# Tidying of the constant table, the stage driver and the entry point of the hybrid attention and MoE step kernel

A Trainium2 kernel in raw Bass, reviewed for correctness before it was run.

## The reference

~~~python
import math
import functools
import jax
import jax.numpy as jnp
from jax import lax
import numpy as np
D_MODEL = 1024
BATCH = 1
SEQ = 1024
DEPTH = 1
DEC_BATCH = 8
DEC_SEQ = 1
PAST_LEN = 8192
PAGE_SIZE = 128
EPS = 1e-6
Q_BLOCK = 128
MLA_HEADS = 8
MLA_NOPE = 64
MLA_ROPE = 32
MLA_V = 64
Q_LORA = 256
KV_LORA = 128
ROPE_BASE = 10000.0
MLA_SCALE = (MLA_NOPE + MLA_ROPE) ** -0.5
DSA_HEADS = 8
DSA_HEAD_DIM = 64
DSA_SCALE = DSA_HEAD_DIM ** -0.5
IDX_HEADS = 8
IDX_DIM = 64
IDX_TOPK_MAX = 256
REL_BUCKETS = 32
REL_MAX_DIST = 128
N_EXPERTS = 64
TOP_K = 6
N_GROUPS = 8
TOPK_GROUPS = 4
D_EXPERT = 256
D_SHARED = 256
ROUTED_SCALE = 2.5
EXPERT_BLOCK = 128
MLA_OUT = MLA_HEADS * MLA_V
DSA_OUT = DSA_HEADS * DSA_HEAD_DIM
MIX_WIDTH = MLA_OUT + DSA_OUT
IN_SIZES = (Q_LORA, KV_LORA, MLA_ROPE, DSA_OUT, DSA_OUT, DSA_OUT, IDX_HEADS * IDX_DIM, IDX_DIM, IDX_HEADS)
D_IN = Q_LORA + KV_LORA + MLA_ROPE + 3 * DSA_OUT + IDX_HEADS * IDX_DIM + IDX_DIM + IDX_HEADS
kernel_name = 'hymba_mla_dsa_moe_adaln_step'
def rms_norm(x, g):
    xf = x.astype(jnp.float32)
    y = xf * lax.rsqrt(jnp.mean(xf * xf, axis=-1, keepdims=True) + EPS)
    return (y * g.astype(jnp.float32)).astype(x.dtype)
def adaln(c, w_ada, b_ada):
    mod = (jax.nn.silu(c) @ w_ada + b_ada)[:, None, :]
    return jnp.split(mod, 6, axis=-1)
def rope(x, pos):
    half = x.shape[-1] // 2
    inv = ROPE_BASE ** (-jnp.arange(half, dtype=jnp.float32) / half)
    ang = pos.astype(jnp.float32)[..., None] * inv
    cos, sin = jnp.cos(ang), jnp.sin(ang)
    x1 = x[..., :half].astype(jnp.float32)
    x2 = x[..., half:].astype(jnp.float32)
    return jnp.concatenate([x1 * cos - x2 * sin, x2 * cos + x1 * sin], axis=-1).astype(x.dtype)
def t5_bucket(dist):
    exact = REL_BUCKETS // 2
    d = jnp.maximum(dist, 0)
    logd = jnp.log(jnp.maximum(d, 1).astype(jnp.float32) / exact) / math.log(REL_MAX_DIST / exact)
    far = jnp.minimum(exact + (logd * (REL_BUCKETS - exact)).astype(jnp.int32), REL_BUCKETS - 1)
    return jnp.where(d < exact, d, far)
def project_mixers(h, pos, w_in, g_q_lora, w_q_up, g_kv_lora, g_mla_qn, g_mla_qr, g_mla_kr, g_dsa_q, g_dsa_k):
    B, T, _ = h.shape
    q_lat, kv_lat, kr_raw, q_d, k_d, v_d, q_i, k_i, w_i = jnp.split(
        h @ w_in, np.cumsum(IN_SIZES)[:-1].tolist(), axis=-1)
    q = (rms_norm(q_lat, g_q_lora) @ w_q_up).reshape(B, T, MLA_HEADS, MLA_NOPE + MLA_ROPE)
    q_nope = rms_norm(q[..., :MLA_NOPE], g_mla_qn)
    q_rope = rope(rms_norm(q[..., MLA_NOPE:], g_mla_qr), pos[..., None])
    c_kv = rms_norm(kv_lat, g_kv_lora)
    k_rope = rope(rms_norm(kr_raw, g_mla_kr), pos)
    q_d = rms_norm(q_d.reshape(B, T, DSA_HEADS, DSA_HEAD_DIM), g_dsa_q)
    k_d = rms_norm(k_d.reshape(B, T, DSA_HEADS, DSA_HEAD_DIM), g_dsa_k)
    v_d = v_d.reshape(B, T, DSA_HEADS, DSA_HEAD_DIM)
    q_i = q_i.reshape(B, T, IDX_HEADS, IDX_DIM)
    w_i = w_i * IDX_HEADS ** -0.5
    return (q_nope, q_rope, c_kv, k_rope, q_d, k_d, v_d, q_i, k_i, w_i)
def split_kv_up(w_kv_up):
    w = w_kv_up.reshape(KV_LORA, MLA_HEADS, MLA_NOPE + MLA_V)
    return w[..., :MLA_NOPE], w[..., MLA_NOPE:]
def mla_keys(c_kv, w_uk, g_kn):
    return rms_norm(jnp.einsum('...c,chd->...hd', c_kv, w_uk), g_kn)
def mla_attend(q_nope, q_rope, k_nope, k_rope, c_kv, key_pos, q_pos, w_uv):
    s = (jnp.einsum('qhd,shd->hqs', q_nope, k_nope).astype(jnp.float32)
         + jnp.einsum('qhr,sr->hqs', q_rope, k_rope).astype(jnp.float32)) * MLA_SCALE
    s = jnp.where((key_pos[None, :] <= q_pos[:, None])[None], s, -jnp.inf)
    p = jax.nn.softmax(s, axis=-1).astype(c_kv.dtype)
    o_lat = jnp.einsum('hqs,sc->qhc', p, c_kv)
    return jnp.einsum('qhc,chv->qhv', o_lat, w_uv).reshape(q_nope.shape[0], MLA_OUT)
def indexer_select(q_idx, w_idx, k_idx, key_pos, q_pos, n_sel):
    r = jax.nn.relu(jnp.einsum('qhd,sd->qhs', q_idx, k_idx).astype(jnp.float32) * IDX_DIM ** -0.5)
    score = jnp.einsum('qh,qhs->qs', w_idx.astype(jnp.float32), r)
    causal = key_pos[None, :] <= q_pos[:, None]
    _, sel = lax.top_k(jnp.where(causal, score, -jnp.inf), n_sel)
    return sel, key_pos[sel] <= q_pos[:, None]
def dsa_attend(q, k_sel, v_sel, sel_pos, valid, q_pos, rel_bias):
    s = jnp.einsum('qhd,qkhd->hqk', q, k_sel).astype(jnp.float32) * DSA_SCALE
    bias = rel_bias[t5_bucket(q_pos[:, None] - sel_pos)].astype(jnp.float32)
    s = jnp.where(valid[None], s + jnp.transpose(bias, (2, 0, 1)), -jnp.inf)
    p = jax.nn.softmax(s, axis=-1).astype(v_sel.dtype)
    return jnp.einsum('hqk,qkhd->qhd', p, v_sel).reshape(q.shape[0], DSA_OUT)
def gather_rows(cache, pages, new, idx, past):
    p = jnp.minimum(idx, past - 1)
    old = cache[pages[p // PAGE_SIZE], p % PAGE_SIZE]
    fresh = new[jnp.clip(idx - past, 0, new.shape[0] - 1)]
    in_past = (idx < past).reshape(idx.shape + (1,) * (old.ndim - idx.ndim))
    return jnp.where(in_past, old, fresh)
def mixers_prompt(m, w_uk, w_uv, g_mla_kn, rel_bias):
    q_nope, q_rope, c_kv, k_rope, q_d, k_d, v_d, q_i, k_i, w_i = m
    B, T = c_kv.shape[:2]
    n_blocks = T // Q_BLOCK
    n_sel = min(IDX_TOPK_MAX, T // 4)
    key_pos = jnp.arange(T)
    k_nope = mla_keys(c_kv, w_uk, g_mla_kn)
    def mla_block(i):
        q0 = i * Q_BLOCK
        q_pos = q0 + jnp.arange(Q_BLOCK)
        qn = lax.dynamic_slice_in_dim(q_nope, q0, Q_BLOCK, axis=1)
        qr = lax.dynamic_slice_in_dim(q_rope, q0, Q_BLOCK, axis=1)
        return jax.vmap(mla_attend, in_axes=(0, 0, 0, 0, 0, None, None, None))(
            qn, qr, k_nope, k_rope, c_kv, key_pos, q_pos, w_uv)
    o_mla = lax.map(mla_block, jnp.arange(n_blocks))
    o_mla = jnp.moveaxis(o_mla, 0, 1).reshape(B, T, MLA_OUT)
    def dsa_block(j):
        b, i = j // n_blocks, j % n_blocks
        q0 = i * Q_BLOCK
        q_pos = q0 + jnp.arange(Q_BLOCK)
        sl = lambda a: lax.dynamic_slice_in_dim(a[b], q0, Q_BLOCK, axis=0)
        sel, valid = indexer_select(sl(q_i), sl(w_i), k_i[b], key_pos, q_pos, n_sel)
        return dsa_attend(sl(q_d), k_d[b][sel], v_d[b][sel], key_pos[sel], valid, q_pos, rel_bias)
    o_dsa = lax.map(dsa_block, jnp.arange(B * n_blocks)).reshape(B, T, DSA_OUT)
    return jnp.concatenate([o_mla, o_dsa], axis=-1)
def mixers_sample(m, cache_lat, cache_kr, cache_k, cache_v, cache_idx, page_table,
                  w_uk, w_uv, g_mla_kn, rel_bias):
    q_nope, q_rope, c_kv, k_rope, q_d, k_d, v_d, q_i, k_i, w_i = m
    T = c_kv.shape[1]
    past = page_table.shape[1] * PAGE_SIZE
    L = past + T
    key_pos = jnp.arange(L)
    q_pos = past + jnp.arange(T)
    n_sel = min(IDX_TOPK_MAX, L // 4)
    def past_rows(cache, pages):
        return cache[pages].reshape((past,) + cache.shape[2:])
    def mla_seq(args):
        qn, qr, cn, krn, pages = args
        lat = jnp.concatenate([past_rows(cache_lat, pages), cn], axis=0)
        kr = jnp.concatenate([past_rows(cache_kr, pages), krn], axis=0)
        return mla_attend(qn, qr, mla_keys(lat, w_uk, g_mla_kn), kr, lat, key_pos, q_pos, w_uv)
    o_mla = lax.map(mla_seq, (q_nope, q_rope, c_kv, k_rope, page_table))
    def dsa_seq(qd, kd, vd, qi, ki, wi, pages):
        keys_idx = jnp.concatenate([past_rows(cache_idx, pages), ki], axis=0)
        sel, valid = indexer_select(qi, wi, keys_idx, key_pos, q_pos, n_sel)
        k_sel = gather_rows(cache_k, pages, kd, sel, past)
        v_sel = gather_rows(cache_v, pages, vd, sel, past)
        return dsa_attend(qd, k_sel, v_sel, sel, valid, q_pos, rel_bias)
    o_dsa = jax.vmap(dsa_seq)(q_d, k_d, v_d, q_i, k_i, w_i, page_table)
    return jnp.concatenate([o_mla, o_dsa], axis=-1)
def swiglu(x, w_gu, w_down):
    g, u = jnp.split(x @ w_gu, 2, axis=-1)
    return (jax.nn.silu(g) * u) @ w_down
def routed_experts(x, eidx, gate, w_e_gu, w_e_down):
    N, D = x.shape
    A = N * TOP_K
    blk = int(min(EXPERT_BLOCK, max(8, A // N_EXPERTS)))
    flat_e = eidx.reshape(-1)
    order = jnp.argsort(flat_e)
    e_sorted = flat_e[order]
    counts = jnp.zeros((N_EXPERTS,), jnp.int32).at[flat_e].add(1)
    start = jnp.cumsum(counts) - counts
    padded = (counts + blk - 1) // blk * blk
    pad_end = jnp.cumsum(padded)
    slot = (pad_end - padded)[e_sorted] + jnp.arange(A) - start[e_sorted]
    n_blocks = -(-(A + N_EXPERTS * (blk - 1)) // blk)
    n_slots = n_blocks * blk
    slot_token = jnp.full((n_slots,), N, jnp.int32).at[slot].set((order // TOP_K).astype(jnp.int32))
    slot_gate = jnp.zeros((n_slots,), x.dtype).at[slot].set(gate.reshape(-1)[order])
    block_expert = jnp.minimum(
        jnp.searchsorted(pad_end, jnp.arange(n_blocks) * blk, side='right'), N_EXPERTS - 1)
    x_pad = jnp.concatenate([x, jnp.zeros((1, D), x.dtype)], axis=0)
    xb = x_pad[slot_token].reshape(n_blocks, blk, D)
    yb = lax.map(lambda a: swiglu(a[0], w_e_gu[a[1]], w_e_down[a[1]]), (xb, block_expert))
    y = jnp.zeros((N + 1, D), x.dtype).at[slot_token].add(yb.reshape(n_slots, D) * slot_gate[:, None])
    return y[:N]
def moe(h, w_router, b_router, w_e_gu, w_e_down, w_s_gu, w_s_down):
    B, T, D = h.shape
    xt = h.reshape(B * T, D)
    N = xt.shape[0]
    scores = jax.nn.sigmoid((xt @ w_router).astype(jnp.float32))
    biased = scores + b_router.astype(jnp.float32)
    grp_score = lax.top_k(biased.reshape(N, N_GROUPS, N_EXPERTS // N_GROUPS), 2)[0].sum(-1)
    _, top_g = lax.top_k(grp_score, TOPK_GROUPS)
    gmask = jnp.any(top_g[..., None] == jnp.arange(N_GROUPS), axis=1)
    masked = jnp.where(jnp.repeat(gmask, N_EXPERTS // N_GROUPS, axis=1), biased, -jnp.inf)
    _, eidx = lax.top_k(masked, TOP_K)
    w = jnp.take_along_axis(scores, eidx, axis=1)
    w = w / jnp.sum(w, axis=-1, keepdims=True) * ROUTED_SCALE
    routed = routed_experts(xt, eidx, w.astype(xt.dtype), w_e_gu, w_e_down)
    return (routed + swiglu(xt, w_s_gu, w_s_down)).reshape(B, T, D)
def setup_inputs(seed: int = 0) -> dict:
    key = jax.random.key(seed)
    ks = iter(jax.random.split(key, 48))
    nrm = lambda shape, scale=1.0: jax.random.normal(next(ks), shape, jnp.float32) * scale
    gain = lambda shape: 1.0 + 0.05 * jax.random.normal(next(ks), shape, jnp.float32)
    n_pages = PAST_LEN // PAGE_SIZE
    n_used = DEC_BATCH * n_pages
    n_pool = n_used + max(1, n_used // 4)
    pool = lambda *tail: nrm((DEPTH, n_pool, PAGE_SIZE) + tail)
    return {
        'x_prompt': nrm((BATCH, SEQ, D_MODEL)),
        'x_sample': nrm((DEC_BATCH, DEC_SEQ, D_MODEL)),
        'cache_mla_latent': pool(KV_LORA),
        'cache_mla_krope': pool(MLA_ROPE),
        'cache_dsa_k': pool(DSA_HEADS, DSA_HEAD_DIM),
        'cache_dsa_v': pool(DSA_HEADS, DSA_HEAD_DIM),
        'cache_idx_k': pool(IDX_DIM),
        'page_table': jax.random.permutation(next(ks), n_pool)[:n_used].reshape(DEC_BATCH, n_pages).astype(jnp.int32),
        'c_prompt': nrm((BATCH, D_MODEL)),
        'c_sample': nrm((DEC_BATCH, D_MODEL)),
        'rel_bias': nrm((REL_BUCKETS, DSA_HEADS), 0.5),
        'w_ada': nrm((DEPTH, D_MODEL, 6 * D_MODEL), 0.5 * D_MODEL ** -0.5),
        'b_ada': nrm((DEPTH, 6 * D_MODEL), 0.02),
        'g_attn_norm': gain((DEPTH, D_MODEL)),
        'w_in': nrm((DEPTH, D_MODEL, D_IN), D_MODEL ** -0.5),
        'g_q_lora': gain((DEPTH, Q_LORA)),
        'w_q_up': nrm((DEPTH, Q_LORA, MLA_HEADS * (MLA_NOPE + MLA_ROPE)), Q_LORA ** -0.5),
        'g_kv_lora': gain((DEPTH, KV_LORA)),
        'w_kv_up': nrm((DEPTH, KV_LORA, MLA_HEADS * (MLA_NOPE + MLA_V)), KV_LORA ** -0.5),
        'g_mla_qn': gain((DEPTH, MLA_NOPE)),
        'g_mla_qr': gain((DEPTH, MLA_ROPE)),
        'g_mla_kn': gain((DEPTH, MLA_NOPE)),
        'g_mla_kr': gain((DEPTH, MLA_ROPE)),
        'g_dsa_q': gain((DEPTH, DSA_HEAD_DIM)),
        'g_dsa_k': gain((DEPTH, DSA_HEAD_DIM)),
        'w_out': nrm((DEPTH, MIX_WIDTH, D_MODEL), MIX_WIDTH ** -0.5),
        'g_ffn_norm': gain((DEPTH, D_MODEL)),
        'w_router': nrm((DEPTH, D_MODEL, N_EXPERTS), D_MODEL ** -0.5),
        'b_router': nrm((DEPTH, N_EXPERTS), 0.01),
        'w_e_gu': nrm((DEPTH, N_EXPERTS, D_MODEL, 2 * D_EXPERT), D_MODEL ** -0.5),
        'w_e_down': nrm((DEPTH, N_EXPERTS, D_EXPERT, D_MODEL), D_EXPERT ** -0.5),
        'w_s_gu': nrm((DEPTH, D_MODEL, 2 * D_SHARED), D_MODEL ** -0.5),
        'w_s_down': nrm((DEPTH, D_SHARED, D_MODEL), D_SHARED ** -0.5),
    }
def reference(x_prompt, x_sample, cache_mla_latent, cache_mla_krope, cache_dsa_k, cache_dsa_v,
              cache_idx_k, page_table, c_prompt, c_sample, rel_bias, w_ada, b_ada, g_attn_norm,
              w_in, g_q_lora, w_q_up, g_kv_lora, w_kv_up, g_mla_qn, g_mla_qr, g_mla_kn, g_mla_kr,
              g_dsa_q, g_dsa_k, w_out, g_ffn_norm, w_router, b_router, w_e_gu, w_e_down,
              w_s_gu, w_s_down):
    past = page_table.shape[1] * PAGE_SIZE
    pos_p = jnp.arange(x_prompt.shape[1])[None, :]
    pos_s = past + jnp.arange(x_sample.shape[1])[None, :]
    xp, xs = x_prompt, x_sample
    new_p, new_s = [], []
    for l in range(DEPTH):
        w_uk, w_uv = split_kv_up(w_kv_up[l])
        proj = functools.partial(
            project_mixers, w_in=w_in[l], g_q_lora=g_q_lora[l], w_q_up=w_q_up[l], g_kv_lora=g_kv_lora[l],
            g_mla_qn=g_mla_qn[l], g_mla_qr=g_mla_qr[l], g_mla_kr=g_mla_kr[l],
            g_dsa_q=g_dsa_q[l], g_dsa_k=g_dsa_k[l])
        ffn = functools.partial(
            moe, w_router=w_router[l], b_router=b_router[l], w_e_gu=w_e_gu[l], w_e_down=w_e_down[l],
            w_s_gu=w_s_gu[l], w_s_down=w_s_down[l])
        sa_p, ca_p, ga_p, sf_p, cf_p, gf_p = adaln(c_prompt, w_ada[l], b_ada[l])
        sa_s, ca_s, ga_s, sf_s, cf_s, gf_s = adaln(c_sample, w_ada[l], b_ada[l])
        mp = proj(rms_norm(xp, g_attn_norm[l]) * (1 + ca_p) + sa_p, pos_p)
        ms = proj(rms_norm(xs, g_attn_norm[l]) * (1 + ca_s) + sa_s, pos_s)
        o_p = mixers_prompt(mp, w_uk, w_uv, g_mla_kn[l], rel_bias)
        o_s = mixers_sample(ms, cache_mla_latent[l], cache_mla_krope[l], cache_dsa_k[l], cache_dsa_v[l],
                            cache_idx_k[l], page_table, w_uk, w_uv, g_mla_kn[l], rel_bias)
        xp = xp + ga_p * (o_p @ w_out[l])
        xs = xs + ga_s * (o_s @ w_out[l])
        xp = xp + gf_p * ffn(rms_norm(xp, g_ffn_norm[l]) * (1 + cf_p) + sf_p)
        xs = xs + gf_s * ffn(rms_norm(xs, g_ffn_norm[l]) * (1 + cf_s) + sf_s)
        new_p.append((mp[2], mp[3], mp[5], mp[6], mp[8]))
        new_s.append((ms[2], ms[3], ms[5], ms[6], ms[8]))
    sp = [jnp.stack(a) for a in zip(*new_p)]
    ss = [jnp.stack(a) for a in zip(*new_s)]
    return (xp, xs, sp[0], sp[1], sp[2], sp[3], sp[4], ss[0], ss[1], ss[2], ss[3], ss[4])
_drawn_inputs = setup_inputs
def setup_inputs(seed=0):
    import zlib
    import numpy as np
    out = dict(_drawn_inputs(seed))
    spreads = {}
    factors = {'cache_mla_latent': 8.0,
     'cache_mla_krope': 8.0,
     'g_q_lora': 8.0,
     'g_mla_qn': 8.0,
     'g_mla_qr': 8.0,
     'g_mla_kn': 7.918,
     'g_dsa_q': 6.49}
    for name, (base, spread) in spreads.items():
        noise = np.random.default_rng([zlib.crc32(name.encode()), seed]).standard_normal(out[name].shape)
        drawn = base * np.exp(spread * noise) if base else spread * noise
        out[name] = jnp.asarray(drawn.astype(out[name].dtype))
    for name, factor in factors.items():
        out[name] = (out[name] * factor).astype(out[name].dtype)
    return out
~~~

## The kernel before

This version passed the check below.

Parts that the change does not touch are left out, as marked.

~~~python
import math
from contextlib import ExitStack
import numpy as np
import concourse.bass as bass
from concourse import mybir
F32 = mybir.dt.float32
I32 = mybir.dt.int32
U32 = mybir.dt.uint32
BF16 = mybir.dt.bfloat16
ALU = mybir.AluOpType
ACT = mybir.ActivationFunctionType
AX = mybir.AxisListType
RMAX = bass.bass_isa.ReduceOp.max
P = 128
D = 1024
KD = D // P
SEQ, NS, PAST, PAGE = 1024, 8, 8192, 128
NT = SEQ // P
NTOK = SEQ + NS
NPG = PAST // PAGE
EPS = 1e-6
H, NOPE, ROPE, VD = 8, 64, 32, 64
QK = NOPE + ROPE
QL, KVL, IDX = 256, 128, 64
MLA_SCALE = QK ** -0.5
DSA_SCALE = 64 ** -0.5
TOPK = 256
NB_REL = 32
NE, TK, NG, TKG, DE = 64, 6, 8, 4, 256
ROUTED_SCALE = 2.5
C_Q, C_KV, C_KR = 0, 256, 384
C_QD, C_KD, C_VD, C_QI, C_KI, C_WI = 416, 928, 1440, 1952, 2464, 2528
D_IN = 2536
NEG = -3.0e38
NC9 = NS + 1
NBLK = NE + (NTOK * TK - NE) // P
NBLK += NBLK % 2
SLOTS = NBLK * P
BIGM = 1.0e9
def t5_bucket(d):
    exact = NB_REL // 2
    if d < exact:
        return max(d, 0)
    return min(exact + int(math.log(d / exact) / math.log(128 / exact) * (NB_REL - exact) + 1e-9), NB_REL - 1)
def shape_constants():
    c = {}
    i, j = np.arange(P)[:, None], np.arange(P)[None, :]
    c["ident"] = (i == j)
    c["causal"] = np.where(j <= i, 0.0, NEG)
    c["before"] = (i < j)
    c["ones"] = np.ones((P, P))
    c["same_half"] = (i // 64 == j // 64)
    c["before_half"] = (i < j) & (i // 64 == j // 64)
    c["iota"] = np.arange(P)[None, :] + np.zeros((P, 1))
    c["part"] = i
    c["page_of"] = i % 64
    c["half32"] = 16.0 * (i // 64)
    c["half_neg"] = np.where(np.stack([i[:, 0] < 64, i[:, 0] >= 64], 1), 0.0, NEG)
    c["half_one"] = np.stack([i[:, 0] < 64, i[:, 0] >= 64], 1)
    c["fresh_neg"] = np.where(i % 64 == 63, 0.0, NEG)
    dist = np.arange(384) - 127
    b = np.array([t5_bucket(int(x)) for x in dist])
    c["rel_onehot"] = np.concatenate([b[None, :] == np.arange(NB_REL)[:, None], np.zeros((P - NB_REL, 384))])
    thr = [min(x for x in range(0, 200) if t5_bucket(x) >= k) for k in range(1, NB_REL)]
    c["rel_from"] = np.array(thr)[None, :] + np.zeros((P, 1))
    c["row8"] = np.where(i == NS, 1.0, 0.0) + np.zeros((1, P))
    hb = np.zeros((P, H, 64))
    for p in range(16):
        hb[p, p % 8] = 1.0
    c["own_head"] = hb.reshape(P, 512)
    es = np.zeros((P, NS, NS))
    for p in range(16):
        for s in range(NS):
            es[p, s, s] = p < 8
    c["to_row"] = es.reshape(P, NS * NS)
    ep = np.zeros((P, NS // 2, NS))
    for p in range(16):
        for s in range(NS // 2):
            ep[p, s, 2 * s + p // 8] = 1.0
    c["to_pair"] = ep.reshape(P, NS // 2 * NS)
    c["lower8"] = np.tile((np.arange(8)[None, :] < np.arange(8)[:, None]).reshape(1, 64), (P, 1))
    c["is_token"] = np.stack([np.ones(P)] * NT + [np.arange(P) < NS], 1)
    c["bits"] = np.zeros((P, 31))
    c = {k: np.asarray(v, np.float32) for k, v in c.items()}
    c["bits"] = (np.int32(1) << np.arange(30, -1, -1, dtype=np.int32)).view(np.float32)[None, :] + np.zeros((P, 1), np.float32)
    b = np.empty((P, 31), np.int32)
    b[:] = np.int32(1) << np.arange(30, -1, -1, dtype=np.int32)
    c["bits"] = b.view(np.float32)
    at, cols = {}, []
    n = 0
    for k, v in c.items():
        at[k] = (n, v.shape[1])
        cols.append(v)
        n += v.shape[1]
    return at, np.ascontiguousarray(np.concatenate(cols, 1))
def rope_table():
    half = ROPE // 2
    inv = (np.float32(10000.0) ** (-np.arange(half, dtype=np.float32) / np.float32(half))).astype(np.float32)
    pos = np.concatenate([np.arange(SEQ), np.full(NS, PAST)]).astype(np.float32)
    a = (pos[:, None] * inv[None, :]).astype(np.float32)
    return np.concatenate([np.cos(a), np.sin(a)], 1).astype(np.float32)
CONST_AT, CONST = shape_constants()
def build(nc, T, STOP=99):
    root = ExitStack()
    with root:
        sem_cache = {}
        def sem(name):
            if name not in sem_cache:
                sem_cache[name] = nc.alloc_semaphore(name)
            return sem_cache[name]
        stage_name = [""]
        def alloc(ctx):
            def sb(name, shape, dt=F32):
                return ctx.enter_context(nc.sbuf_tensor(stage_name[0] + name, shape, dt))
            def ps(name, dt=F32):
                return ctx.enter_context(nc.psum_tensor(stage_name[0] + name, [P, 512], dt))
            return sb, ps
        sb, _ = alloc(root)
        K = sb("K", [P, CONST.shape[1]])
        G = {"K": K, "c": lambda k: K[:, CONST_AT[k][0]:CONST_AT[k][0] + CONST_AT[k][1]]}
        for n in ("Aa", "Ba", "Af", "Bf"):
            G[n] = sb(n, [P, KD, NC9])
        G["lg"] = sb("lg", [P, NT + 1, NE])
        G["gate"] = sb("gate", [P, NT + 1, TK])
        G["slot"] = sb("slot", [P, NT + 1, 8], I32)
        G["expert"] = sb("expert", [2, P], I32)
        G["nblk"] = sb("nblk", [1, 1], I32)
        G["list"] = sb("list", [P, NBLK], I32)
        stages = [stage_ada, stage_in, stage_mix]
        stages += [globals()[n] for n in STAGES]
        for n, st in enumerate(stages):
            if n < STOP:
                stage_name[0] = st.__name__[6:] + "_"
                with ExitStack() as ctx:
                    st(nc, T, G, sem, *alloc(ctx))
                nc.clear_and_free_semaphores(list(sem_cache.values()))
                nc.all_engine_barrier()
                sem_cache.clear()
STAGES = ["stage_prompt", "stage_sample", "stage_out", "stage_dispatch", "stage_shared", "stage_routed", "stage_combine"]
def serial(eng, s):
    n = [0]
    def link(ins):
        n[0] += 1
        ins.then_inc(s, 1)
        eng.wait_ge(s, n[0])
    return link
def stage_ada(nc, T, G, sem, sb, ps):
    K, c = G["K"], G["c"]
    NCH = 6 * D // 512
    cs = sb("cs", [NC9, D])
    sc = sb("sc", [NC9, D])
    cT = sb("cT", [P, KD, NC9])
    W = [sb(f"Wada{i}", [P, KD, 512]) for i in range(3)]
    mod = sb("mod", [NC9, 6 * D])
    badd = sb("badd", [NC9, 6 * D])
    gr = sb("gr", [2 * KD, P])
    gT = sb("gT", [P, 2 * KD])
    one = sb("one", [P, KD * NC9])
    pt, pg, pm = ps("pt"), ps("pg"), [ps("pm0"), ps("pm1")]
    s_k, s_c, s_w = sem("ada_const"), sem("ada_c"), [sem(f"ada_w{i}") for i in range(3)]
    s_sc, s_cT, s_cTs, s_mm, s_mod, s_out = (sem("ada_" + n) for n in ("silu", "cT", "cTs", "mm", "mod", "out"))
    s_tr, s_gt, s_v = sem("ada_tr"), sem("ada_gt"), sem("ada_v")
    with nc.Block() as block:
        @block.sync
        def _(sp):
            sp.dma_start(K[:, :], T["const"]).then_inc(s_k, 16)
            sp.dma_start(cs[0:NS, :], T["c_sample"]).then_inc(s_c, 16)
            sp.dma_start(cs[NS:NC9, :], T["c_prompt"]).then_inc(s_c, 16)
            sp.dma_start(gr[0:KD, :], T["g_attn_norm"][0].rearrange("(k p) -> k p", p=P)).then_inc(s_c, 16)
            sp.dma_start(gr[KD:2 * KD, :], T["g_ffn_norm"][0].rearrange("(k p) -> k p", p=P)).then_inc(s_c, 16)
            sp.dma_start(badd[:, :], T["b_ada"].to_broadcast([NC9, 6 * D])).then_inc(s_c, 16)
            for g in range(NCH):
                if g >= 3:
                    sp.wait_ge(s_mm, g - 2)
                sp.dma_start(W[g % 3][:, :, :], T["w_ada"][0, :, 512 * g:512 * g + 512]
                             .rearrange("(k p) n -> p k n", p=P)).then_inc(s_w[g % 3], 16)
            sp.wait_ge(s_mod, NCH)
            sp.dma_start(T["mod"], mod[:, :]).then_inc(s_out, 16)
            sp.wait_ge(s_out, 16)
        @block.scalar
        def _(act):
            act.wait_ge(s_c, 80)
            act.activation(sc[:, :], cs[:, :], ACT.Sigmoid).then_inc(s_sc, 1)
        @block.tensor
        def _(pe):
# ... lines 186 to 200 left out
            pe.wait_ge(s_gt, 2)
            for j, part in enumerate((0, 1, 3, 4)):
                for k in range(KD):
                    a = part * D + k * P
# ... lines 205 to 208 left out
        def _(dve):
# ... lines 210 to 221 left out
            dve.wait_ge(s_tr, 1)
            for j, (a, b) in enumerate((("Aa", "Ba"), ("Af", "Bf"))):
                n = KD * NC9
                link(dve.tensor_copy(G[b][:, :, :].rearrange("p k n -> p (k n)"), pg[:, 2 * j * n:(2 * j + 1) * n]))
# ... lines 226 to 233 left out
def stage_in(nc, T, G, sem, sb, ps):
# ... lines 235 to 239 left out
    pr = [sb(f"pr{i}", [P, D_IN]) for i in range(2)]
    junk, st = sb("junk", [P, D]), sb("st", [P, 4, NT + 1])
    epst = sb("epst", [P, 1])
    pt = [ps("pt0"), ps("pt1")]
    pp = [ps(f"pp{i}") for i in range(5)]
    cols = [(0, 512), (512, 1024), (1024, 1536), (1536, 2048), (2048, D_IN)]
    s_w, s_x, s_ss, s_rs, s_xn, s_t, s_h, s_p, s_e, s_o, s_eps, s_b = (
        sem("in_" + n) for n in ("w", "x", "ss", "rstd", "xn", "t", "h", "p", "evac", "out", "eps", "b"))
# ... lines 248 to 250 left out
    with nc.Block() as block:
        @block.sync
        def _(sp):
            for t, R in tiles():
# ... lines 255 to 257 left out
                if t == 0:
                    for g, (a, b) in enumerate(cols):
                        sp.dma_start(Win[:, :, a:b], T["w_in"][0, :, a:b].rearrange("(k p) n -> p k n", p=P)).then_inc(s_wc[g], 16)
        def evac(eng, t, groups):
            R = P if t < NT else NS
            for g in groups:
                a, b = cols[g]
                if t >= 2:
                    eng.wait_ge(s_os[t % 2], 16 * (t // 2))
# ... lines 267 to 272 left out
        def _(act):
            act.wait_ge(s_eps, 1)
            for t, R in tiles():
                act.wait_ge(s_xs[t % 2], 16 * (t // 2 + 1))
                if t >= 1:
                    act.wait_ge(s_rs, 2 * t)
                act.activation(junk[0:R, :], x[t % 2][0:R, :], ACT.Square, accum_out=st[0:R, 0, t:t + 1]).then_inc(s_ss, 1)
                act.wait_ge(s_ss, t + 1)
                act.activation(st[0:R, 1, t:t + 1], st[0:R, 0, t:t + 1], ACT.Sqrt, scale=1.0 / D, bias=epst[0:R, 0:1]).then_inc(s_rs, 1)
                act.wait_ge(s_rs, 2 * t + 2)
                if t >= 2:
                    act.wait_ge(s_t, t - 1)
                act.activation(xn[t % 2][0:R, :], x[t % 2][0:R, :], ACT.Copy, scale=st[0:R, 2, t:t + 1]).then_inc(s_xn, 1)
                if t >= 1:
                    evac(act, t - 1, (1, 3))
# ... lines 288 to 296 left out
        def _(pe):
# ... lines 298 to 306 left out
            for t, R in tiles():
                if t < NT:
                    turn(*tiles()[t + 1])
                pe.wait_ge(s_h, 8 * (t + 1))
                for g, (a, b) in enumerate(cols):
                    if t == 0:
                        pe.wait_ge(s_wc[g], 16)
# ... lines 314 to 320 left out
        def _(dve):
            dve.memset(epst[:, :], EPS).then_inc(s_eps, 1)
            for t, R in tiles():
                dve.wait_ge(s_rs, 2 * t + 1)
                dve.reciprocal(st[0:R, 2, t:t + 1], st[0:R, 1, t:t + 1]).then_inc(s_rs, 1)
                dve.wait_ge(s_t, t + 1)
                if t >= 2:
# ... lines 328 to 341 left out
def stage_mix(nc, T, G, sem, sb, ps):
# ... lines 343 to 371 left out
    NR = 8
    with nc.Block() as block:
# ... lines 374 to 385 left out
        def _(act):
            act.wait_ge(s_vm, 1)
            n = 0
            for t, R in tiles():
                for j, (w, cnt) in enumerate(((QL, 1), (KVL, 1), (ROPE, 1), (64, 8), (64, 8), (64, 8), (32, 8), (64, 8))):
                    n += 1
                    act.wait_ge(s_root, n)
# ... lines 393 to 406 left out
        def _(pool):
            for t, R in tiles():
# ... lines 409 to 426 left out
                pool.wait_ge(s_te, 8 * t + 8)
                cols = slice(t * P, t * P + R)
                pool.dma_start(T["qmT"][:, :, cols].rearrange("h d s -> d h s"), tq[0:QK, 0:8, 0:R]).then_inc(s_o, 16)
                pool.dma_start(T["kmT"][:, :, cols].rearrange("h d s -> d h s"), tq[0:QK, 8:16, 0:R]).then_inc(s_o, 16)
                pool.dma_start(T["tdT"][0:7, :, cols].rearrange("h d s -> d h s"), td[:, 0:7, 0:R]).then_inc(s_o, 16)
                pool.dma_start(T["tdT"][7:13, :, cols].rearrange("h d s -> d h s"), td[:, 7:13, 0:R]).then_inc(s_o, 16)
                pool.wait_ge(s_o, 16 * 14 * (t + 1))
                pool.sem_inc(s_rd, 1)
        @block.tensor
        def _(pe):
            pe.wait_ge(s_w, 160)
            nb = [0]
            def turn(srcs, R):
                n = nb[0]
                if n >= 3:
                    pe.wait_ge(s_te, n - 2)
                for a, s in enumerate(srcs):
                    m = pe.transpose(pT[n % 3][0:s.shape[1], a * P:a * P + R], s, c("ident")[0:R, 0:R])
                m.then_inc(s_tT, 1)
                nb[0] += 1
            for t, R in tiles():
                I = c("ident")[0:R, 0:R]
# ... lines 449 to 529 left out
def stage_prompt(nc, T, G, sem, sb, ps):
    c = G["c"]
    FIRST = TOPK // P
    widths = [(i + 1) * P for i in range(NT)]
    at = [sum(widths[FIRST:i]) for i in range(NT)]
    kiT = sb("kiT", [P, SEQ])
    U = sb("U", [P, sum(widths[FIRST:])])
    bias = sb("bias", [P, H, 2 * P])
    sel_phase = ExitStack()
    with sel_phase as ctx:
        def sb1(name, shape, dt=F32):
            return ctx.enter_context(nc.sbuf_tensor(name, shape, dt))
        def ps1(name):
            return ctx.enter_context(nc.psum_tensor(name, [P, 512], F32))
        index_and_select(nc, T, G, sem, sb1, ps1, kiT, U, bias, FIRST, widths, at)
    with ExitStack() as ctx:
        def sb2(name, shape, dt=F32):
            return ctx.enter_context(nc.sbuf_tensor(name, shape, dt))
        def ps2(name):
            return ctx.enter_context(nc.psum_tensor(name, [P, 512], F32))
        attend(nc, T, G, sem, sb2, ps2, U, bias, FIRST, widths, at)
def index_and_select(nc, T, G, sem, sb, ps, kiT, U, bias, FIRST, widths, at):
    c = G["c"]
    NSEL = NT - FIRST
# ... lines 554 to 566 left out
    s_bit = sem("ix_bit")
    with nc.Block() as block:
        @block.sync
        def _(sp):
# ... lines 571 to 616 left out
        def _(dve):
# ... lines 618 to 623 left out
            for j in range(NSEL):
                w = widths[FIRST + j]
                u = U[:, at[FIRST + j]:at[FIRST + j] + w]
                for h in range(H):
                    dve.wait_ge(s_r, n + 1)
# ... lines 629 to 636 left out
            dve.wait_ge(s_a, n)
            tiles_ = [(j, widths[FIRST + j], at[FIRST + j]) for j in range(NSEL)]
            for j, w, a in tiles_:
                link(dve.tensor_tensor(U[:, a + w - P:a + w], U[:, a + w - P:a + w], c("causal"), ALU.add))
# ... lines 641 to 652 left out
            link(dve.tensor_scalar(goal[:, :], goal[:, :], -1.0, None, ALU.add))
            bits = c("bits").bitcast(I32)
            dve.sem_inc(s_bit, 1)
            per = NSEL + 4
            with dve.Fori(0, 31) as k:
                dve.wait_ge(s_bit, k * per + 1)
                dve.tensor_tensor(cand[:, :], best[:, :], bits[:, bass.ds(k, 1)].to_broadcast([P, NSEL]),
                                  ALU.bitwise_or).then_inc(s_bit, 1)
                dve.wait_ge(s_bit, k * per + 2)
# ... lines 662 to 666 left out
                dve.wait_ge(s_bit, k * per + 3 + NSEL)
                dve.tensor_scalar(keep[:, :], keep[:, :], 31, bits[:, bass.ds(k, 1)], ALU.arith_shift_right,
                                  ALU.bitwise_and).then_inc(s_bit, 1)
                dve.wait_ge(s_bit, k * per + 4 + NSEL)
# ... lines 671 to 687 left out
def attend(nc, T, G, sem, sb, ps, U, bias, FIRST, widths, at):
# ... lines 689 to 691 left out
    V = [sb("vmS", [P, NT, 512]), sb("vdS", [P, NT, 512])]
# ... lines 693 to 696 left out
    S = [sb(f"S{i}", [P, SEQ]) for i in range(2)]
    Pr = [sb(f"Pr{i}", [P, SEQ]) for i in range(2)]
    PT = [sb(f"PT{i}", [P, NT, P]) for i in range(2)]
    O = [sb(f"O{i}", [P, D]) for i in range(2)]
# ... lines 701 to 705 left out
    pO = [ps("aO0"), ps("aO1")]
    names = ("k", "v", "S", "nm", "P", "T", "evd", "eva", "O", "on", "row", "mb", "st", "mx")
    s_k, s_vv, s_S, s_nm, s_P, s_T, s_evd, s_eva, s_O, s_on, s_row, s_mb, s_st, s_mx = (sem("at_" + n) for n in names)
    s_q, s_out = [sem("at_q0"), sem("at_q1")], [sem("at_o0"), sem("at_o1")]
    items = [(i, g, h) for i in range(NT) for g in range(2) for h in range(H)]
    groups, gfirst = [], []
    for n, (i, g, h) in enumerate(items):
        gfirst.append(len(groups))
        groups += [(n, b, min(4, i + 1 - b)) for b in range(0, i + 1, 4)]
    gfirst.append(len(groups))
    def by_dve(upto):
        return (upto + 1) // 2
    with nc.Block() as block:
        @block.sync
        def _(sp):
# ... lines 721 to 723 left out
            for i in range(NT):
# ... lines 725 to 729 left out
                if i == 0:
                    sp.dma_start(kmT[0:QK, :, :], T["kmT"][:, :, 0:SEQ].rearrange("h d s -> d h s")).then_inc(s_k, 16)
                    sp.dma_start(kdT[:, :, :], T["tdT"][4:8, :, 0:SEQ].rearrange("h d s -> d h s")).then_inc(s_k, 16)
                    for g, n in enumerate(("vm", "vd")):
                        sp.dma_start(V[g][:, :, :], T[n][0:SEQ, :].rearrange("(t p) d -> p t d", p=P)).then_inc(s_vv, 16)
                if i >= 2:
# ... lines 736 to 741 left out
        def _(pool):
# ... lines 743 to 745 left out
            for i in range(NT):
                if i >= 2:
                    pool.wait_ge(s_nm, 16 * (i - 1))
                w = min(2 * P, widths[i])
                m = U[:, at[i] + widths[i] - w:at[i] + widths[i]] if i >= FIRST else open_row[:, SEQ - w:SEQ]
                pool.tensor_tensor(mb[i % 2][:, :, 2 * P - w:2 * P], bias[:, :, 2 * P - w:2 * P],
                                   m.unsqueeze(1).to_broadcast([P, H, w]), ALU.add).then_inc(s_mb, 1)
# ... lines 753 to 827 left out
        def _(dve):
            dve.wait_ge(s_row, 2)
            nmx = [0]
            def scale_and_max(n):
# ... lines 832 to 838 left out
                cuts = sorted({0, w} | {x for x in (512, w - near) if 0 < x < w})
                parts = list(zip(cuts, cuts[1:]))
                for a, (z, e) in enumerate(parts):
                    if g == 0:
                        m = open_row[:, SEQ - w + z:SEQ - w + e]
# ... lines 844 to 846 left out
                    else:
                        m = U[:, at[i] + z:at[i] + e]
                    zb = z // 512
                    dve.tensor_tensor_reduce(out=S[k][:, z:e], in0=pS[k][zb][:, z - 512 * zb:e - 512 * zb], in1=m,
# ... lines 851 to 872 left out
def scoped(nc):
    ctx = ExitStack()
    def sb(name, shape, dt=F32):
        return ctx.enter_context(nc.sbuf_tensor(name, shape, dt))
    def ps(name):
        return ctx.enter_context(nc.psum_tensor(name, [P, 512], F32))
    return ctx, sb, ps
def stage_sample(nc, T, G, sem, sb, ps):
    pages = sb("pages", [P, NS // 2], I32)
    pagef = sb("pagef", [P, NS // 2])
    SD = sb("SD", [P, NS // 2, PAGE + 1])
    ctx, sb1, ps1 = scoped(nc)
    with ctx:
        sample_index(nc, T, G, sem, sb1, ps1, pages, pagef, SD)
    ctx, sb1, ps1 = scoped(nc)
    with ctx:
        sample_mla(nc, T, G, sem, sb1, ps1, pagef)
    gpos, grow = sb("gpos", [P, 16]), sb("grow", [P, 16], I32)
    ctx, sb1, ps1 = scoped(nc)
    with ctx:
        sample_select(nc, T, G, sem, sb1, ps1, pagef, SD, gpos, grow)
    ctx, sb1, ps1 = scoped(nc)
    with ctx:
        sample_dsa(nc, T, G, sem, sb1, ps1, gpos, grow)
def sample_index(nc, T, G, sem, sb, ps, pages, pagef, SD):
    c = G["c"]
    NP2 = NS // 2
    KI = [sb(f"KI{i}", [P, PAGE + 1, IDX]) for i in range(2)]
    qr = sb("dqr", [NS, H, 2, IDX])
    QB = sb("QB", [P, NS, 2, H])
    KT = [sb(f"KT{i}", [P, 512]) for i in range(2)]
    WB = sb("WB", [P, NP2, H])
    RL = [sb(f"RL{i}", [P, 32, H]) for i in range(2)]
# ... lines 906 to 1034 left out
def sample_mla(nc, T, G, sem, sb, ps, pagef):
# ... lines 1036 to 1038 left out
    L = sb("L", [P, NSL, KVL])
    KR = sb("KR", [P, NSL, ROPE])
    LT = [sb(f"LT{i}", [P, 512]) for i in range(3)]
    SQ = [sb(f"SQ{i}", [P, 512]) for i in range(2)]
# ... lines 1043 to 1047 left out
    QG = sb("QG", [64, H, NS])
    WT = sb("WT", [64, H, P])
    QT = sb("QT", [P, NS, H])
    QR = sb("QR", [P, NP2, 4, 2, H])
# ... lines 1052 to 1080 left out
    with nc.Block() as block:
# ... lines 1082 to 1121 left out
        def _(pe):
# ... lines 1123 to 1155 left out
            def products(u):
# ... lines 1157 to 1159 left out
                N = pN[cg % 2][:, :].rearrange("p (s w) -> p s w", w=32)
# ... lines 1161 to 1240 left out
        def _(dve):
# ... lines 1242 to 1264 left out
            for u, (pr, ch, k, cnt) in enumerate(uses):
# ... lines 1266 to 1273 left out
                if u in chunk_end:
# ... lines 1275 to 1278 left out
                    N = pN[cg % 2][:, :].rearrange("p (s w) -> p s w", w=32)
# ... lines 1280 to 1319 left out
def sample_select(nc, T, G, sem, sb, ps, pagef, SD, gpos, grow):
    c = G["c"]
    NP2, NSL = NS // 2, PAGE + 1
    N_ALL = 64 * NSL
    NPOOL = T["cache_idx_k"].shape[1]
# ... lines 1325 to 1330 left out
    A = sb("zA", [P, NSL, 32])
    B = sb("zB", [P, NSL, 2, 16])
# ... lines 1333 to 1338 left out
    per = NP2 + 4
    with nc.Block() as block:
        @block.tensor
        def _(pe):
# ... lines 1343 to 1345 left out
            total(0, "same_half")
            with pe.Fori(0, 31) as k:
                pe.wait_ge(s_bit, k * per + 2 + NP2)
                pe.matmul(pC[:, 0:NP2], c("same_half"), cnt[:, :], start=True, stop=True).then_inc(s_bp, 1)
# ... lines 1350 to 1362 left out
        def _(sp):
            sp.wait_ge(s_lc, NP2)
            for a, n in enumerate(("dpos", "drow")):
                sp.dma_start(T[n].rearrange("n a b -> a n b"), lst[:, :, 16 * a:16 * a + 16]).then_inc(s_o, 16)
            sp.wait_ge(s_o, 32)
            for a, n in enumerate(("dpos", "drow")):
                sp.dma_start(ld[a][:, :], T[n].rearrange("n (s h a) b -> (n s h) (a b)", s=2, h=2)).then_inc(s_i, 16)
        @block.vector
        def _(dve):
# ... lines 1372 to 1385 left out
            for pr in range(NP2):
                link(dve.tensor_scalar(SD[:, pr, :], SD[:, pr, :], sgn[:, pr:pr + 1], None, ALU.mult))
            bits = c("bits").bitcast(I32)
            dve.sem_inc(s_bit, 1)
            with dve.Fori(0, 31) as k:
                dve.wait_ge(s_bit, k * per + 1)
                dve.tensor_tensor(cand[:, :], best[:, :], bits[:, bass.ds(k, 1)].to_broadcast([P, NP2]),
                                  ALU.bitwise_or).then_inc(s_bit, 1)
                dve.wait_ge(s_bit, k * per + 2)
# ... lines 1395 to 1399 left out
                dve.wait_ge(s_bit, k * per + 3 + NP2)
                dve.tensor_scalar(keep[:, :], keep[:, :], 31, bits[:, bass.ds(k, 1)], ALU.arith_shift_right,
                                  ALU.bitwise_and).then_inc(s_bit, 1)
                dve.wait_ge(s_bit, k * per + 4 + NP2)
# ... lines 1404 to 1462 left out
def sample_dsa(nc, T, G, sem, sb, ps, gpos, grow):
    c = G["c"]
    KS, VS = sb("KS", [P, 16, 512]), sb("VS", [P, 16, 512])
# ... lines 1466 to 1468 left out
    M = sb("yM", [P, 16, NB_REL - 1])
# ... lines 1470 to 1472 left out
    PN, PF = sb("PN", [P, 16, H]), sb("PF", [P, 16, H])
# ... lines 1474 to 1479 left out
    s_b, s_kk, s_vv, s_v, s_m, s_M, s_p, s_e, s_o, s_n, s_r, s_c, s_st, s_dn = (
        sem("dy_" + n) for n in ("b", "k", "vv", "v", "m", "M", "p", "e", "o", "n", "r", "c", "st", "dn"))
    s_k1 = [sem(f"dy_k{j}") for j in range(16)]
    k_rows = T["cache_dsa_k"][0].rearrange("n s h d -> (n s) (h d)")
    v_rows = T["cache_dsa_v"][0].rearrange("n s h d -> (n s) (h d)")
    with nc.Block() as block:
        @block.sync
        def _(sp):
# ... lines 1488 to 1579 left out
TOKP = (NT + 1) * P
def stage_out(nc, T, G, sem, sb, ps):
# ... lines 1582 to 1591 left out
    hT = sb("hT", [P, KD, P])
    junk, st, epst = sb("ojunk", [P, D]), sb("ost", [P, 3, NT + 1]), sb("oeps", [P, 1])
    lg = G["lg"]
    pT, pY, pR = [ps(f"oT{i}") for i in range(4)], [ps("oY0"), ps("oY1")], ps("oR")
# ... lines 1596 to 1599 left out
    with nc.Block() as block:
# ... lines 1601 to 1671 left out
        def _(act):
# ... lines 1673 to 1686 left out
            for t, R in tiles():
# ... lines 1688 to 1692 left out
                if t:
                    act.wait_ge(s_ss, t)
                act.activation(junk[0:R, :], x1[t % 2][0:R, :], ACT.Square, accum_out=st[0:R, 0, t:t + 1]).then_inc(s_ss, 1)
                act.wait_ge(s_ss, t + 1)
                act.activation(st[0:R, 1, t:t + 1], st[0:R, 0, t:t + 1], ACT.Sqrt, scale=1.0 / D, bias=epst[0:R, 0:1]).then_inc(s_rt, 1)
            ht(*tiles()[NT])
        @block.vector
        def _(dve):
# ... lines 1701 to 1705 left out
            A = mod["cf"]
            for a, R in ((0, P), (1, NS)):
                link(dve.scalar_tensor_tensor(out=A[a][0:R, :], in0=A[a][0:R, :], scalar=1.0, in1=gf[0:R, :], op0=ALU.add, op1=ALU.mult))
            for t, R in tiles():
# ... lines 1710 to 1724 left out
                dve.wait_ge(s_rt, t + 1)
                link(dve.reciprocal(st[0:R, 2, t:t + 1], st[0:R, 1, t:t + 1]))
                link(dve.scalar_tensor_tensor(out=h2[t % 2][0:R, :], in0=x1[t % 2][0:R, :], scalar=st[0:R, 2, t:t + 1], in1=A[a][0:R, :],
                                              op0=ALU.mult, op1=ALU.mult))
                dve.tensor_tensor(h2[t % 2][0:R, :], h2[t % 2][0:R, :], mod["sf"][a][0:R, :], ALU.add).then_inc(s_h, 1)
            dve.wait_ge(s_r, NT + 1)
            dve.tensor_copy(lg[0:NS, NT, :], pR[0:NS, 0:NE]).then_inc(s_lg, 1)
def stage_dispatch(nc, T, G, sem, sb, ps):
    c, lg = G["c"], G["lg"]
    NTT = NT + 1
# ... lines 1735 to 1750 left out
    W = NTT * NE
    f = lambda a: a[:, :, :].rearrange("p t e -> p (t e)")
    with nc.Block() as block:
# ... lines 1754 to 1764 left out
        def _(pool):
            pool.wait_ge(s_zd, 16)
            pool.wait_ge(s_sl, 1)
            for t in range(NTT):
                R = P if t < NT else NS
# ... lines 1770 to 1784 left out
        def _(dve):
# ... lines 1786 to 1871 left out
            dve.wait_ge(s_lt, 1)
            link(dve.tensor_copy(G["list"][:, :], pL[:, 0:NBLK]))
    with nc.Block() as block:
        @block.sync
        def _(sp):
            sp.dma_start(G["nblk"][0:1, :], G["expert"][1:2, 0:1]).then_inc(s_m, 16)
            sp.wait_ge(s_m, 16)
def swiglu_blocks(nc, T, G, sem, sb, ps, pre, n_pairs, shared):
    c = G["c"]
    WG = [sb(f"{pre}WG{i}", [P, KD, 2 * DE]) for i in range(2)]
    WD = [sb(f"{pre}WD{i}", [P, 2, D]) for i in range(2)]
    X = [sb(f"{pre}X{i}", [P, D]) for i in range(2)]
    XT = [sb(f"{pre}XT{i}", [P, KD, P]) for i in range(2)]
    sg = [sb(f"{pre}sg{i}", [P, DE]) for i in range(2)]
    av = [sb(f"{pre}av{i}", [P, DE]) for i in range(2)]
    AT = [sb(f"{pre}AT{i}", [P, 2, P]) for i in range(2)]
    Y = [sb(f"{pre}Y{i}", [P, D]) for i in range(2)]
    ix = [sb(f"{pre}ix{i}", [P, 1], I32) for i in range(2)]
    pX, pG, pA, pY = [ps(pre + "pX0"), ps(pre + "pX1")], [ps(pre + "pG0"), ps(pre + "pG1")], ps(pre + "pA"), [ps(pre + "pY0"), ps(pre + "pY1")]
    names = ("ix", "xt", "xea", "xed", "gu", "sg", "a1", "a", "at", "ate", "y", "yea", "yed", "k")
    s_ix, s_xt, s_xea, s_xed, s_gu, s_sg, s_a1, s_a, s_at, s_ate, s_y, s_yea, s_yed, s_k = (sem(pre + n) for n in names)
    s_w, s_wd, s_x, s_st = ([sem(f"{pre}{n}{i}") for i in range(2)] for n in ("w", "wd", "x", "st"))
    s_z, s_zd = sem(pre + "z"), sem(pre + "zd")
    zero = None if shared else sb(pre + "zero", [P, D])
    out = T["ysh"] if shared else T["yblk"]
    def run(eng, body):
        if shared:
            with eng.Fori(0, n_pairs) as i:
                body(i)
        else:
            used = eng.value_load(G["nblk"][0:1, 0:1], min_val=0, max_val=NBLK)
            with eng.Fori(0, n_pairs) as i:
                with eng.If(i * 2 < used):
                    body(i)
    with nc.Block() as block:
        @block.sync
        def _(sp):
# ... lines 1909 to 1931 left out
            used = sp.value_load(G["nblk"][0:1, 0:1], min_val=0, max_val=NBLK)
            with sp.Fori(0, n_pairs) as i:
                with sp.If(i * 2 < used):
                    body(i)
# ... lines 1936 to 2007 left out
        def _(dve):
# ... lines 2009 to 2012 left out
            def body(i):
                if not shared:
                    for u in range(2):
                        dve.wait_ge(s_xt, i * 4 + 1)
                        dve.tensor_copy(ix[u][:, :], G["list"][:, bass.ds(i * 2 + u, 1)]).then_inc(s_ix, 1)
                for u in range(2):
                    dve.wait_ge(s_xt, i * 4 + 2 * u + 2 + 1)
# ... lines 2020 to 2034 left out
            run(dve, body)
    with nc.Block() as block:
        @block.sync
        def _(sp):
# ... lines 2039 to 2041 left out
            else:
                used = sp.value_load(G["nblk"][0:1, 0:1], min_val=0, max_val=NBLK)
                with sp.Fori(0, n_pairs) as i:
                    with sp.If(i * 2 < used):
                        for u in range(2):
                            sp.wait_ge(s_st[u], i * 16 + 32)
                        sp.sem_inc(s_z, 1)
                    with sp.If((n_pairs - 1 - i) * 2 >= used):
                        sp.wait_ge(s_zd, i * 16 + 16)
                        sp.sem_inc(s_z, 1)
def stage_shared(nc, T, G, sem, sb, ps):
    swiglu_blocks(nc, T, G, sem, sb, ps, "sh_", (NT + 2) // 2, True)
def stage_routed(nc, T, G, sem, sb, ps):
    swiglu_blocks(nc, T, G, sem, sb, ps, "ex_", NBLK // 2, False)
def stage_combine(nc, T, G, sem, sb, ps):
    acc = [sb(f"cacc{i}", [P, D]) for i in range(2)]
    x1 = [sb(f"cx1{i}", [P, D]) for i in range(2)]
    E = [sb(f"cE{i}", [P, TK, D]) for i in range(2)]
# ... lines 2060 to 2062 left out
    y_p, y_s = T["o0"][0], T["o1"].rearrange("b s d -> (b s) d")
    with nc.Block() as block:
        @block.sync
        def _(sp):
            sp.dma_start(gf[:, :], T["mod"][NS:NC9, 5 * D:6 * D].to_broadcast([P, D])).then_inc(s_m, 16)
            sp.dma_start(gfs[:, :], T["mod"][0:NS, 5 * D:6 * D]).then_inc(s_m, 16)
            for t, R in tiles():
                if t >= 2:
                    sp.wait_ge(s_o[t % 2], 16 * (t // 2))
                sp.dma_start(acc[t % 2][0:R, :], T["ysh"][t * P:t * P + R, :]).then_inc(s_in[t % 2], 16)
                sp.dma_start(x1[t % 2][0:R, :], T["x1"][t * P:t * P + R, :]).then_inc(s_in[t % 2], 16)
        @block.gpsimd
        def _(pool):
            for t, R in tiles():
                if t >= 2:
                    pool.wait_ge(s_r, t - 1)
                for k in range(TK):
                    pool.indirect_dma_start(out=E[t % 2][0:R, k, :], out_offset=None, in_=T["yblk"],
                                            in_offset=bass.IndirectOffsetOnAxis(ap=G["slot"][0:R, t, k:k + 1], axis=0)).then_inc(s_e[t % 2], 16)
        @block.scalar
        def _(act):
            for t, R in tiles():
                act.wait_ge(s_r, t + 1)
                act.dma_start(token_rows(y_p, y_s, t), acc[t % 2][0:R, :]).then_inc(s_o[t % 2], 16)
            act.wait_ge(s_o[0], 16 * 5)
            act.wait_ge(s_o[1], 16 * 4)
        @block.vector
        def _(dve):
            link = serial(dve, s_v)
            dve.wait_ge(s_m, 32)
            for t, R in tiles():
                a = acc[t % 2][0:R, :]
                dve.wait_ge(s_in[t % 2], 32 * (t // 2 + 1))
                dve.wait_ge(s_e[t % 2], 16 * TK * (t // 2 + 1))
                for k in range(TK):
                    link(dve.scalar_tensor_tensor(out=a, in0=E[t % 2][0:R, k, :], scalar=G["gate"][0:R, t, k:k + 1], in1=a,
                                                  op0=ALU.mult, op1=ALU.add))
                link(dve.tensor_tensor(a, a, gf[:, :] if t < NT else gfs[:, :], ALU.mult))
                dve.tensor_tensor(a, a, x1[t % 2][0:R, :], ALU.add).then_inc(s_r, 1)
_INS = ['x_prompt', 'x_sample', 'cache_mla_latent', 'cache_mla_krope', 'cache_dsa_k', 'cache_dsa_v', 'cache_idx_k',
        'page_table', 'c_prompt', 'c_sample', 'rel_bias', 'w_ada', 'b_ada', 'g_attn_norm', 'w_in', 'g_q_lora', 'w_q_up',
        'g_kv_lora', 'w_kv_up', 'g_mla_qn', 'g_mla_qr', 'g_mla_kn', 'g_mla_kr', 'g_dsa_q', 'g_dsa_k', 'w_out', 'g_ffn_norm',
        'w_router', 'b_router', 'w_e_gu', 'w_e_down', 'w_s_gu', 'w_s_down']
_OUTS = [(1, SEQ, D), (NS, 1, D), (1, 1, SEQ, KVL), (1, 1, SEQ, ROPE), (1, 1, SEQ, H, 64), (1, 1, SEQ, H, 64),
         (1, 1, SEQ, IDX), (1, NS, 1, KVL), (1, NS, 1, ROPE), (1, NS, 1, H, 64), (1, NS, 1, H, 64), (1, NS, 1, IDX)]
_SCRATCH = {"mod": (NC9, 6 * D), "p": (NTOK, D_IN), "wi": (NTOK, H), "vm": (NTOK, 512), "vd": (NTOK, 512), "qm": (NTOK, H * QK),
            "qd": (NTOK, 512), "qmT": (H, QK, NTOK), "kmT": (H, QK, NTOK), "tdT": (13, P, NTOK), "mixT": (D, NTOK), "x1": (NTOK, D),
            "h2": ((NT + 2) * P, D), "yblk": (SLOTS, D), "ysh": ((NT + 2) * P, D), "score": (SEQ, SEQ), "omix": (NTOK, D), "pad": (2, P),
            "dpos": (NS // 2, 32, 16), "drow": (NS // 2, 32, 16)}
STOP_AT = 99
def kernel(**inputs):
    import concourse.bacc as _bacc
    from concourse.bass_utils import run_bass_kernel_spmd as _run
    nc = _bacc.Bacc("TRN2", target_bir_lowering=False, num_devices=1)
    arrays, T = {}, {}
    def give(name, a):
        a = np.ascontiguousarray(a)
        arrays[f"in_{name}"] = a
        T[name] = nc.dram_tensor(f"in_{name}", a.shape, mybir.dt.from_np(a.dtype), kind="ExternalInput").ap()
    for name in _INS:
        give(name, inputs[name])
    give("const", CONST)
    give("rope", rope_table())
    for name, shape in _SCRATCH.items():
        T[name] = nc.dram_tensor(f"s_{name}", shape, F32).ap()
    T["slot_tok"] = nc.dram_tensor("s_slot_tok", (SLOTS, 1), I32).ap()
    for i, shape in enumerate(_OUTS):
        T[f"o{i}"] = nc.dram_tensor(f"out_{i}", shape, F32, kind="ExternalOutput").ap()
    build(nc, T, STOP_AT)
    r = _run(nc, [arrays], core_ids=[0])
    return tuple(r.results[0][f"out_{i}"] for i in range(len(_OUTS)))
~~~

## The change

The edit removes development scaffolding from a finished kernel. The table of constants now builds its row of single-bit masks once. The driver walks one explicit tuple of ten stages instead of a list assembled by name and cut at a stop index. The stop parameter disappears from `build` and from `kernel`, and the emitted program is meant to stay the same.

~~~diff
--- before.py
+++ after.py
@@ -79,16 +79,13 @@
             ep[p, s, 2 * s + p // 8] = 1.0
     c["to_pair"] = ep.reshape(P, NS // 2 * NS)
     c["lower8"] = np.tile((np.arange(8)[None, :] < np.arange(8)[:, None]).reshape(1, 64), (P, 1))
     c["is_token"] = np.stack([np.ones(P)] * NT + [np.arange(P) < NS], 1)
-    c["bits"] = np.zeros((P, 31))
     c = {k: np.asarray(v, np.float32) for k, v in c.items()}
-    c["bits"] = (np.int32(1) << np.arange(30, -1, -1, dtype=np.int32)).view(np.float32)[None, :] + np.zeros((P, 1), np.float32)
     b = np.empty((P, 31), np.int32)
     b[:] = np.int32(1) << np.arange(30, -1, -1, dtype=np.int32)
     c["bits"] = b.view(np.float32)
-    at, cols = {}, []
-    n = 0
+    at, cols, n = {}, [], 0
     for k, v in c.items():
         at[k] = (n, v.shape[1])
         cols.append(v)
         n += v.shape[1]
@@ -99,9 +96,9 @@
     pos = np.concatenate([np.arange(SEQ), np.full(NS, PAST)]).astype(np.float32)
     a = (pos[:, None] * inv[None, :]).astype(np.float32)
     return np.concatenate([np.cos(a), np.sin(a)], 1).astype(np.float32)
 CONST_AT, CONST = shape_constants()
-def build(nc, T, STOP=99):
+def build(nc, T):
     root = ExitStack()
     with root:
         sem_cache = {}
         def sem(name):
@@ -125,19 +122,16 @@
         G["slot"] = sb("slot", [P, NT + 1, 8], I32)
         G["expert"] = sb("expert", [2, P], I32)
         G["nblk"] = sb("nblk", [1, 1], I32)
         G["list"] = sb("list", [P, NBLK], I32)
-        stages = [stage_ada, stage_in, stage_mix]
-        stages += [globals()[n] for n in STAGES]
-        for n, st in enumerate(stages):
-            if n < STOP:
-                stage_name[0] = st.__name__[6:] + "_"
-                with ExitStack() as ctx:
-                    st(nc, T, G, sem, *alloc(ctx))
-                nc.clear_and_free_semaphores(list(sem_cache.values()))
-                nc.all_engine_barrier()
-                sem_cache.clear()
-STAGES = ["stage_prompt", "stage_sample", "stage_out", "stage_dispatch", "stage_shared", "stage_routed", "stage_combine"]
+        for st in (stage_ada, stage_in, stage_mix, stage_prompt, stage_sample, stage_out, stage_dispatch, stage_shared, stage_routed,
+                   stage_combine):
+            stage_name[0] = st.__name__[6:] + "_"
+            with ExitStack() as ctx:
+                st(nc, T, G, sem, *alloc(ctx))
+            nc.clear_and_free_semaphores(list(sem_cache.values()))
+            nc.all_engine_barrier()
+            sem_cache.clear()
 def serial(eng, s):
     n = [0]
     def link(ins):
         n[0] += 1
@@ -2108,9 +2102,8 @@
 _SCRATCH = {"mod": (NC9, 6 * D), "p": (NTOK, D_IN), "wi": (NTOK, H), "vm": (NTOK, 512), "vd": (NTOK, 512), "qm": (NTOK, H * QK),
             "qd": (NTOK, 512), "qmT": (H, QK, NTOK), "kmT": (H, QK, NTOK), "tdT": (13, P, NTOK), "mixT": (D, NTOK), "x1": (NTOK, D),
             "h2": ((NT + 2) * P, D), "yblk": (SLOTS, D), "ysh": ((NT + 2) * P, D), "score": (SEQ, SEQ), "omix": (NTOK, D), "pad": (2, P),
             "dpos": (NS // 2, 32, 16), "drow": (NS // 2, 32, 16)}
-STOP_AT = 99
 def kernel(**inputs):
     import concourse.bacc as _bacc
     from concourse.bass_utils import run_bass_kernel_spmd as _run
     nc = _bacc.Bacc("TRN2", target_bir_lowering=False, num_devices=1)
@@ -2127,7 +2120,7 @@
         T[name] = nc.dram_tensor(f"s_{name}", shape, F32).ap()
     T["slot_tok"] = nc.dram_tensor("s_slot_tok", (SLOTS, 1), I32).ap()
     for i, shape in enumerate(_OUTS):
         T[f"o{i}"] = nc.dram_tensor(f"out_{i}", shape, F32, kind="ExternalOutput").ap()
-    build(nc, T, STOP_AT)
+    build(nc, T)
     r = _run(nc, [arrays], core_ids=[0])
     return tuple(r.results[0][f"out_{i}"] for i in range(len(_OUTS)))
~~~

## The check

The check is the build for the chip, then a run in the instruction-level simulator with its race detector on. The run must end, and the outputs must be finite and agree with the reference within bounds. The ways it can end:

A. it passes
B. a data race: two accesses to the same memory (SBUF, PSUM or DRAM) that nothing orders, a PSUM bank conflict among them
C. a semaphore race: a wait that different increments can meet, or an increment or clear that is not ordered with a wait and can change what the wait sees
D. deadlock or hang: instructions wait on each other for ever, whether the build finds the cycle, the simulator stops, or the run times out
E. NaN or inf turns up in an output or on the way
F. wrong values: finite, but they differ from the reference by more than the check allows
G. a read of memory that was never written or still holds another tile's data, or an access out of bounds
H. the build refuses the kernel: no space, an operand or instruction that the hardware rules do not allow, or a check of the builder such as low-precision accumulation
I. the chip stops the program with an error

## The review, before the run

The diff touches only Python that runs before or around emission. The question is therefore whether the emitted instructions, their addresses or the input arrays change at all.

**Constant table, contents.** The old code bound `c["bits"]` three times:
- zeros, before the float32 conversion;
- a `.view(np.float32)` row plus a float zero column;
- `b.view(np.float32)`, from an int32 array filled by `b[:] = np.int32(1) << np.arange(30, -1, -1, dtype=np.int32)`.

Only the last binding reached `cols`, and it is the one kept. `np.empty` is covered in full by `b[:] =`, so nothing uninitialised remains. The view happens after the float32 conversion of the dict, so the masks are never converted as numbers. `np.concatenate` over all-float32 arrays copies bits. Masks below 1<<23 are subnormal patterns and 1<<30 is 2.0, so no mask is a NaN pattern.

**Constant table, layout.** A dict keeps the place of a key's first insertion. The old zeros entry was inserted after `is_token`, as the last key, and the comprehension kept that order. The new code inserts `bits` after the comprehension, again last.

Adding the widths gives:
- 896 for the seven 128-wide tables;
- 8 for `part` through `fresh_neg`;
- 384 + 31 + 128 + 512 + 64 + 32 + 64 + 9 for the rest before `bits`.

So `bits` starts at column 2128 with width 31, and K has 2159 columns in both versions. Every `c(...)` slice and every later SBUF address is unchanged.

**Use of the masks.** The radix searches read `c("bits").bitcast(I32)` with `bass.ds(k, 1)` for k in 0..30, inside 31 columns. `ALU.bitwise_or` and the shift-and-AND need exact patterns. The Trainium skill's page on DVE scalar operands and raw-bit mode says bit-vector operations pass raw bits, and the table delivers the same bytes as before.

**Name reuse.** `b` first holds the bucket table and is consumed by `rel_onehot` before it is rebound. `rel_from` calls `t5_bucket` directly. `n` is set to 0 in the tuple assignment before the loop that advances it.

**Stage order.** The old list was ada, in, mix plus the seven names of `STAGES`. The new tuple has prompt, sample, out, dispatch, shared, routed and combine after the same three, in the same order. The old test `n < STOP` compared 0..9 with 99, so it never skipped a stage. All ten functions are module globals resolved when `build` runs, after the module has loaded.

**Per-stage teardown.** The body keeps its order: set `stage_name[0]`, open the stack, run the stage, leave the stack, `nc.clear_and_free_semaphores(...)`, `nc.all_engine_barrier()`, `sem_cache.clear()`. The first four statements still sit inside the loop at the right depth, and so do the last two. Semaphores are neither cleared earlier nor kept longer. SBUF and PSUM scopes close at the same points.

**Closures.** `sem` and `alloc` capture `sem_cache`, `stage_name` and `nc`. Neither uses the removed loop variable `n`. Tensor prefixes still come from `st.__name__[6:]`, so names are unchanged.

**Entry point.** `build(nc, T)` matches the new signature. The visible uses of `STOP`, `STOP_AT` and `STAGES` are all removed together. The hunk offsets add up to seven net lines removed, so no other edit is hidden.

**Synchronisation and numerics.** No wait, increment, matmul flag, DMA or access pattern is edited. Each count, such as `k * per + 1` over 31 trips, stands as in the version that passed. Races, bank conflicts, hangs and value drift would need a change in emission or in the input arrays, and none is found.

**Least trusted place.** The single remaining `bits` binding deserves the least trust, since a wrong survivor or a moved column would corrupt both top-k searches. The order and byte argument above closes it.

Chances: A 97%, B 0.5%, C 0.3%, D 0.5%, E 0.2%, F 0.6%, G 0.3%, H 0.5%, I 0.1%.

Forecast: A.

## The result

The version passed the check.

## Which parts matter

Each of these was run through the same check:

- the change without its part at lines 83 to 85 (from `c["bits"] = np.zeros((P, 31))`) of the kernel before: passed the check
- the change without its part at lines 89 to 90 (from `at, cols = {}, []`) of the kernel before: passed the check

## Why

The version passed. By the source, the diff changes no emitted instruction and no constant, and the two runs with a part left out also passed.

**The mask row.** In the kernel before, `c["bits"]` is bound to zeros, then to a viewed row plus a zero column, then to `b.view(np.float32)`. Only the last value is present when `for k, v in c.items():` fills `cols`. The change keeps that last binding and drops the other two. `np.empty((P, 31), np.int32)` is filled whole by `b[:] = ...`, so the row holds 31 single-bit words, 1<<30 down to 1<<0, on all 128 partitions.

The final binding comes after `c = {k: np.asarray(v, np.float32) for k, v in c.items()}`, and it is a view. A slip there would matter. If the int32 array had gone through that comprehension without the view, 1<<30 would have become the float 2^30, whose pattern has several bits set. The two `ALU.bitwise_or` searches would then have tested wrong masks. This was not run.

The first run with a part left out keeps the zeros binding and the early viewed row, and it passed. That agrees with both being dead stores.

**Column addresses.** `bits` is the last key in both versions: the old zeros entry was inserted after `is_token`, and the new entry is inserted after the comprehension. The other columns add up to 2128, so K has 2159 columns either way. The place is not needed for correctness in any case, because `at[k] = (n, v.shape[1])` and `cols.append(v)` come from one loop, and `G["c"]` reads `CONST_AT`. A slip that could break the table is a missing or wrong start of `n`. `at, cols, n = {}, [], 0` sets it before the loop. The second run with a part left out restores the two-line form, and it passed.

**Stage order.** The old list is three functions followed by the seven names in `STAGES`. The new tuple has the same ten in the same order. The old test compared n = 0..9 with 99, so it never skipped a stage. Order carries data here: `stage_ada` issues `sp.dma_start(K[:, :], T["const"])`, and later stages read their constants from K. A stage that reads K placed ahead of it would have read unwritten SBUF, which the simulator fills with NaN. This was not run.

**Teardown.** `nc.clear_and_free_semaphores(list(sem_cache.values()))`, `nc.all_engine_barrier()` and `sem_cache.clear()` stay inside the loop, after the `with ExitStack() as ctx:` block has closed. Had the dedent dropped them out of the loop, the explicit barrier between stages would have been lost. Whether a later stage's reuse of SBUF, PSUM and DRAM scratch would then race is not settled here: `stage_prompt` and `stage_sample` reuse memory between their own phases with no such call in the lines shown. The semaphores would also have piled up across ten stages. This was not run.

**Signature.** `def build(nc, T):` and `build(nc, T)` changed together, and the definitions and uses of `STOP`, `STOP_AT` and `STAGES` shown are all gone.

**What the evidence does not settle.** No run isolates the new stage tuple or the signature. They rest on the full version's pass and on reading. No listing of the emitted program is shown, so "the same program" is an inference from the source.

## On a chip

No chip run is shown. By the code, the emitted program should match the kernel before, so this edit adds no question of its own, and anything open about that kernel's timing or arithmetic on silicon stays open. That the subnormal mask patterns survive as pointer scalars rests on the Trainium skill's page on DVE scalar operands and raw-bit mode, which reports NaN payloads and denormals intact on trn2.

## The review in hindsight

The review forecast A, and it was right. The deciding step was to ask first whether emission or input arrays change at all. It then followed the three bindings of `c["bits"]` to the one that reaches `cols`, and compared the ten stages one by one.

Two side remarks are weak. It says "a wrong survivor or a moved column would corrupt both top-k searches". A moved column would not, because `CONST_AT` and the list that is concatenated are filled in the same loop and the column would be looked up at its new place. It also says the hunk offsets "add up to seven net lines removed, so no other edit is hidden". A line count cannot exclude an edit that replaces a line by a line. The diff's own listing of changed lines is what shows that. Neither remark bears on the forecast.

## What to carry to other kernels

When an edit only removes scaffolding around a kernel builder, compare what reaches emission: the final value of each constant, the order and number of stages, and which teardown calls remain inside the loop. For a key bound several times, find the binding that is live when the table is assembled, and check whether a dtype conversion runs before or after it. Bit masks stored in a float table must arrive as a view of the integer bits, not as converted numbers.
